# A change to a kernel

A Trainium2 kernel in raw Bass. Each change is traced through the code before it is run; then its result is given, and at the end why.

## The inputs

From the reference program:

~~~python
D_MODEL = 1024
BATCH = 1
SEQ = 1024
DEPTH = 1
D_MIX = D_MODEL
D_SGU = D_MIX // 2
SGU_GROUPS = 4
SGU_GROUP_DIM = D_SGU // SGU_GROUPS
CHUNK = 128
N_HEADS = 8
HEAD_DIM = (D_MIX - D_SGU) // N_HEADS
N_KV_HEADS = 2
GQA_GROUP = N_HEADS // N_KV_HEADS
ROT_DIM = HEAD_DIM // 4
ROPE_THETA = 500000.0
IDX_HEADS = 8
IDX_DIM = 64
TOPK_MAX = 256
Q_BLOCK = 128
D_FF = 4 * D_MODEL
EPS = 1e-6
COL_SIZES = (D_SGU, D_SGU,
             N_HEADS * HEAD_DIM,
             N_KV_HEADS * HEAD_DIM,
             N_KV_HEADS * HEAD_DIM,
             IDX_HEADS * IDX_DIM,
             IDX_DIM,
             IDX_HEADS)
D_IN = sum(COL_SIZES)
_first_inputs = first_inputs
_narrow_inputs = first_inputs
RWKV_WIDTH = D_MODEL // 2
RWKV_HEAD = 64
RWKV_HEADS = RWKV_WIDTH // RWKV_HEAD
DECAY_LORA = 64
AAA_LORA = 64
GATE_LORA = 128
LNX_EPS = 64e-5
DECAY_SCALE = math.exp(-0.5)
SSM_WIDTH = D_MODEL // 2
SSM_GROUP = 16
SSM_GROUPS = SSM_WIDTH // SSM_GROUP
SSM_STATE = 64
def setup_inputs(seed=0):
    out = dict(first_inputs(seed))
    for name, value in second_inputs(seed + 1).items():
        if name != "x":
            out[name + "_2"] = value
    return out
def setup_inputs(seed=0):
    import zlib
    import numpy as np
    out = dict(_drawn_inputs(seed))
    spreads = {}
    factors = {}
    for name, (base, spread) in spreads.items():
        noise = np.random.default_rng([zlib.crc32(name.encode()), seed]).standard_normal(out[name].shape)
        drawn = base * np.exp(spread * noise) if base else spread * noise
        out[name] = __import__('jax').numpy.asarray(drawn.astype(out[name].dtype))
    for name, factor in factors.items():
        out[name] = (out[name] * factor).astype(out[name].dtype)
    return out
~~~

## The kernel

This version passes the check below. Parts that the changes do not touch are left out, as marked.

~~~python
from contextlib import ExitStack
import numpy as np
import concourse.bass as bass
from concourse import mybir
P = 128
S = 1024
D = 1024
HALF = 512
KT = D // P
NT = S // P
D_SGU = 512
HEADS = 8
# ... lines 13 to 18 left out
CH = 64
# ... lines 20 to 22 left out
RING = 4
EPS = 1e-6
LNX_EPS = 64e-5
DECAY_SCALE = float(np.exp(-0.5))
# ... lines 27 to 37 left out
COLS = [
# ... lines 39 to 61 left out
        self.sem = nc.alloc_semaphore(name) if ctx is None else ctx.enter_context(nc.semaphore(name))
# ... lines 63 to 67 left out
        self.sem, self.of, self.base, self.every = of.sem, of, base, every
# ... lines 69 to 72 left out
        self.nc, self.ctx, self.dram = nc, ctx, dram
        self.names, self.shared, self.passing = {}, {}, None
        self.ring_order, self.ring_turn = [], 0
        self.psum = ctx.enter_context(nc.psum_tensor("psum", [P, 8, HALF], F32))
        self.ring = self.sbuf(ctx, "weight_ring", [P, RING, KT * P])
        self.cols = self.sbuf(ctx, "cols", [P, N_COLS])
# ... lines 79 to 82 left out
        self.slab_loaded = [self.flag(f"slab_loaded_{i}") for i in range(RING)]
        self.slab_used = self.flag("slab_used")
        self.slab_high = self.flag("slab_high")
        self.slab_split = self.flag("slab_split")
# ... lines 87 to 102 left out
        self.load_done = self.flag("load_done")
        self.store_done = self.flag("store_done")
    def sbuf(self, ctx, name, shape, dt=F32):
        n = self.names[name] = self.names.get(name, 0) + 1
        return ctx.enter_context(self.nc.sbuf_tensor(name if n == 1 else f"{name}_{n}", shape, dt))
# ... lines 108 to 125 left out
    def stay_busy(self, pe, bank, times):
        for _ in range(times):
            pe.matmul(self.psum[:, bank, 0:P], self.const("ident"), self.const("ident"), start=True, stop=True)
# ... lines 129 to 132 left out
    def col(self, name, t=0, n=1):
        at = COL_AT[name][0] + t
        return self.cols[:, at:at + n]
    def const(self, name):
        at, n = CONST_AT[name]
        return self.consts[:, at:at + n]
# ... lines 139 to 151 left out
    sem, value = chain
# ... lines 153 to 162 left out
    for slot in range(RING):
# ... lines 164 to 167 left out
    weights, cols = after
    for last in range(total - RING, total):
        slot = last % RING
        sp.wait_ge(K.slab_used.sem, used0 + RING + last + 1)
        sp.dma_start(K.ring[:, slot, 0:cols], weights[slot]).then_inc(K.slab_loaded[slot].sem, 16)
def dense(nc, K, weights, n_tiles, kg, kt, rhs, width, step, on="scalar", post=None, parts=None, to_split=None,
          side=None, before=None, store=None, stored=None, start=None):
# ... lines 175 to 178 left out
    used0, accfree0, post0 = K.slab_used.n, K.acc_free.n, K.posted.n
    high0, split0, tile0 = K.slab_high.n, K.slab_split.n, K.tile_split.n
    loaded0 = [s.n for s in K.slab_loaded]
    uses = per // RING
    total = n_tiles * kg
    psum = K.psum
    ahead, after = K.turn_of_ring()
# ... lines 186 to 313 left out
    for slot in range(RING):
# ... lines 315 to 317 left out
def rms_norm(nc, K, ctx, src, tiles, out, gain, bias=None, add=None, size=None, eps="eps",
             side=None, store=None):
# ... lines 320 to 322 left out
        odd = K.sbuf(ctx, "odd_squares", [P, S])
# ... lines 324 to 326 left out
        sq0, used0, root0, scale0, scaled0 = (K.sq_ready.n, K.sq_used.n, K.root_ready.n,
                                              K.scale_ready.n, K.scaled.n)
# ... lines 329 to 425 left out
def opening(nc, K, x, of, cos, sin, room, w_val):
    LATER = 2 * KT
    FIRST_BY_PE, ALTERNATE = KT + 1, 3
    psum = K.psum
    with ExitStack() as ctx:
# ... lines 431 to 433 left out
        part, row, sq = room[:, 0, :], room[0:1, 1, :], room[:, 2:4, :]
# ... lines 435 to 439 left out
        used0, loaded0, load0 = K.slab_used.n + RING, [f.n for f in K.slab_loaded], K.load_done.n
        sq0, sq_used0, root0, dve0, act0, pe0 = (f.n for f in (K.sq_ready, K.sq_used, K.root_ready, K.dve_done,
                                                               K.act_done, K.pe_done))
        _, after = K.turn_of_ring()
        by_pe = [s for s in range(FIRST_BY_PE, LATER) if (s - FIRST_BY_PE) % 2 == 0 or s > FIRST_BY_PE + 2 * (ALTERNATE - 1)]
        by_dve = [s for s in range(LATER) if s not in by_pe]
        at = {}
# ... lines 447 to 453 left out
        with nc.Block() as block:
            @block.sync
            def _(sp):
                sp.dma_start(K.cols[:], K.dram["cols"]).then_inc(K.setup.sem, 16)
# ... lines 458 to 511 left out
            def _(dve):
# ... lines 513 to 525 left out
                def scale(t):
                    dve.wait_ge(K.root_ready.sem, root0 + 2)
                    c.step(dve.tensor_tensor(out=x[:, t, :], in0=x[:, t, :], in1=root, op=ALU.mult))
# ... lines 529 to 555 left out
            def _(act):
# ... lines 557 to 570 left out
                act.activation(root, psum[:, 4:6, :].rearrange("p b f -> p (b f)"), ACT.Ln, scale=1.0 / D,
                               bias=K.col("eps")).then_inc(K.root_ready.sem, 1)
# ... lines 573 to 590 left out
def rotated_product(nc, K, x, parts, rot, cos, sin, room, val, w_idx, w_val):
    N = 10
    weights = K.dram["w_rot"]
    high, low = parts
    psum = K.psum
    used0, loaded0 = K.slab_used.n + RING, [f.n for f in K.slab_loaded]
    ahead, after = K.turn_of_ring()
    assert ahead
    with ExitStack() as ctx:
        w_high = K.sbuf(ctx, "weight_high", [P, 2, KT * P], F32R)
        w_low = K.sbuf(ctx, "weight_low", [P, 2, KT * P], F32R)
# ... lines 602 to 607 left out
        high0, split0, tile0, xhigh0, kept0 = K.slab_high.n, K.slab_split.n, K.tile_split.n, K.tile_high.n, K.acc_free.n + 2
# ... lines 609 to 614 left out
        with nc.Block() as block:
            @block.sync
            def _(sp):
                def load(t):
                    sp.wait_ge(K.slab_split.sem, split0 + t - RING + 1)
                    sp.dma_start(K.ring[:, t % RING, :], weights[t]).then_inc(K.slab_loaded[t % RING].sem, 16)
# ... lines 621 to 632 left out
            def _(pe):
# ... lines 634 to 651 left out
                for t in range(N):
                    pe.wait_ge(K.slab_split.sem, split0 + t + 1)
# ... lines 654 to 670 left out
            def _(act):
                for k in range(KT):
                    round_tile(act, K, k, x, high)
                for t in range(N):
# ... lines 675 to 677 left out
                    act.activation(rot[:, t, :], two(2 * (t % 2)), ACT.Copy).then_inc(K.acc_free.sem, 1)
            @block.vector
            def _(dve):
                def split_w(t):
                    dve.wait_ge(K.slab_loaded[t % RING].sem, loaded0[t % RING] + 16 * (t // RING + 1))
                    if t >= 2:
                        wait_used(dve, t - 2)
                    split(dve, (K.slab_high.sem, high0 + t + 1), K.ring[:, t % RING, :], w_high[:, t % 2, :], w_low[:, t % 2, :]) \
                        .then_inc(K.slab_split.sem, 1)
                def rotate(t):
# ... lines 688 to 692 left out
                    dve.tensor_tensor(out=rot[:, t, :], in0=rot[:, t, :], in1=cos[:], op=ALU.mult).then_inc(times_cos, 1)
# ... lines 694 to 739 left out
SCORED = [7, 6, 5, 4, 3, 2]
SIGNED = 2
HALF_ULP = 2.0 ** -24 * (1 + 2.0 ** -20)
def index_scores(nc, K, rot, w_idx, score, bits):
    QI, KI, BANKS, RELUS = 5, 9, 4, 3
    steps = [(b, h) for b in SCORED for h in range(HEADS)]
    with ExitStack() as ctx:
# ... lines 747 to 749 left out
        psum = K.psum
# ... lines 751 to 754 left out
        with nc.Block() as block:
# ... lines 756 to 790 left out
            def _(pool):
# ... lines 792 to 794 left out
                pool.memset(score[:, 0:score_at(2)], 0.0).then_inc(causal_done, 1)
                pool.wait_ge(causal_done, 1)
                for b in (0, 1):
                    own = score[:, score_at(b) + b * P:score_at(b + 1)]
                    pool.affine_select(out=own, in_=own, pattern=[[-1, P]], compare_op=ALU.is_ge, fill=NEVER,
                                       base=0, channel_multiplier=1).then_inc(causal_done, 1)
                for a, b in enumerate(SCORED):
                    pool.wait_ge(score_added, HEADS * (a + 1))
# ... lines 803 to 812 stand in the diff
    slabs = 2 * RING
    ahead, after = K.turn_of_ring()
    assert ahead
# ... lines 816 to 823 stand in the diff
        below = K.sbuf(ctx, "below_zero", [P, TILES])
        most, side, grow = (K.sbuf(ctx, n, [P, SIGNED]) for n in ("most_less", "side", "to_next"))
        take, sign, test, top = (ints(n, [P, TILES]) for n in ("bit_taken", "sign_bits", "test_bits", "top_bit"))
        step = ints("step_bits", [P, 31, TILES])
        w = K.sbuf(ctx, "w_spatial", [P, 4, P])
        bias = K.sbuf(ctx, "b_spatial", [P, 4, P])
        ms = K.sbuf(ctx, "mean_squares", [P, NT, 4])
        marks = K.sbuf(ctx, "marks", [P, (SCORED[NARROW] + 1) * P])[:]
        mixed = rot[:, 7:9, :].rearrange("p o (b f) -> p (o b) f", b=2)
        gated_squares = [rot[:, o, :] for o in GATED_SQUARES]
        gated_squared = K.sq_ready
        scrap = mixed[:, 0, :]
# ... lines 836 to 846 stand in the diff
                sp.dma_start(w[:], K.dram["w_spatial"]).then_inc(K.load_done.sem, 16)
                sp.dma_start(bias[:], K.dram["b_spatial"].broadcast_to([P, 4, P])).then_inc(K.load_done.sem, 16)
                for s in range(RING, slabs):
                    sp.wait_ge(K.slab_used.sem, used0 + s + 1)
                    sp.dma_start(K.ring[:, s % RING, :], K.dram["w_u"][s - RING]) \
                        .then_inc(K.slab_loaded[s % RING].sem, 16)
# ... lines 853 to 868 stand in the diff
                        for t in range(KT):
                            mm = pe.matmul(K.psum[:, 7, n * KT + t:n * KT + t + 1], zu[:, n, t * P:(t + 1) * P],
# ... lines 871 to 901 stand in the diff
                        pe.matmul(K.psum[:, GATED_SUM + h, :], K.const("ones"), squares[:, h * HALF:(h + 1) * HALF],
# ... lines 903 to 914 stand in the diff
                    act.activation(zu[:, t, :], K.psum[:, 2 * t:2 * t + 2, :].rearrange("p b f -> p (b f)"),
                                   ACT.Gelu_apprx_tanh).then_inc(gate_gelued, 1)
                def square(n):
                    act.wait_ge(token_gelued, n + 1)
                    if n:
                        act.wait_ge(squared, n)
                    for g in range(4):
                        ins = act.activation(scrap[:, g * P:(g + 1) * P], zv[:, n, g * P:(g + 1) * P], ACT.Square,
# ... lines 923 to 930 stand in the diff
                    ins.then_inc(normed, 1)
                def count_signs(i):
                    act.wait_ge(test_made, i + 1)
                    for j in range(SIGNED):
                        b = SCORED[j]
                        if i:
                            act.wait_ge(signs_counted, SIGNED * (i - 1) + j + 1)
# ... lines 938 to 978 stand in the diff
            @block.gpsimd
            def _(pool):
                def fold_narrow(i):
                    b = SCORED[NARROW]
                    pool.wait_ge(test_made, i + 1)
                    pool.tensor_scalar(marks, score[:, score_at(b):score_at(b + 1)], test[:, NARROW:NARROW + 1].bitcast(F32),
                                       None, op0=ALU.is_ge).then_inc(narrow_folded, 1)
                    for n in range(1, FOLDS):
                        width = (b + 1) * P >> n
# ... lines 988 to 998 stand in the diff
                    g, h = m // 2, m % 2
                    pool.wait_ge(mix_biased, m + 1)
                    pool.tensor_tensor(out=zu[:, g, h * HALF:(h + 1) * HALF], in0=mixed[:, m % 4, :],
                                       in1=zu[:, g, h * HALF:(h + 1) * HALF], op=ALU.mult).then_inc(K.pool_done.sem, 1)
# ... lines 1003 to 1012 stand in the diff
                    if m >= 4:
                        dve.wait_ge(K.pool_done.sem, pool0 + m - 3)
                    dve.scalar_tensor_tensor(
                        out=mixed[:, m % 4, :].rearrange("p (n t) -> p n t", n=4),
                        in0=K.psum[:, m, :].rearrange("p (n t) -> p n t", n=4), scalar=K.col("g_sgu_v", g),
                        in1=bias[:, g:g + 1, :].broadcast_to([P, 4, P]), op0=ALU.mult, op1=ALU.add) \
                        .then_inc(mix_biased, 1)
# ... lines 1020 to 1050 left out
                def add_mod_bias():
                    dve.wait_ge(K.pe_done.sem, pe0 + 1)
                    c(dve.tensor_tensor(out=K.mod[:, 16:48], in0=K.psum[:, 7, 0:32], in1=K.col("b_ada", 16, 32),
                                        op=ALU.add))
                    dve.scalar_tensor_tensor(out=K.mod[:, 32:40], in0=K.mod[:, 32:40], scalar=1.0,
                                             in1=K.col("g_pre_ffn", 0, 8), op0=ALU.add, op1=ALU.mult)
                    for first, gain in ((16, "g_post_mix"), (40, "g_post_ffn")):
# ... lines 1058 to 1065 stand in the diff
                c(dve.tensor_scalar(below[:], count[:], TOPK - 0.5, None, op0=ALU.is_lt))
                c(dve.tensor_copy(take[:], below[:]))
# ... lines 1068 to 1079 left out
                c(dve.tensor_tensor(out=step[:], in0=step[:], in1=bits[:, 1, :].unsqueeze(2).broadcast_to(wide),
                                    op=ALU.bitwise_xor))
                tested = next_test(ours, 30, c.n)
                c.wait(next_test(theirs, 30, tested))
                dve.sem_inc(test_made, 1)
# ... lines 1085 to 1097 stand in the diff
                    c.wait(count_folded(i))
                    taken = c.step(dve.scalar_tensor_tensor(out=take[:, ours], in0=count[:, ours], scalar=TOPK - 0.5,
# ... lines 1100 to 1114 left out
                for j in range(SIGNED):
                    count_above(j, found[:, j:j + 1].bitcast(F32), ALU.is_gt)
                c(dve.scalar_tensor_tensor(out=grow[:], in0=found[:, theirs].bitcast(F32), scalar=-HALF_ULP, in1=side[:],
                                           op0=ALU.mult, op1=ALU.mult))
                c(dve.scalar_tensor_tensor(out=grow[:], in0=count[:, theirs], scalar=TOPK - 0.5, in1=grow[:],
                                           op0=ALU.is_ge, op1=ALU.mult))
# ... lines 1121 to 1127 stand in the diff
    K.sq_ready.n += len(GATED_SQUARES)
    mod_made.n += 1
    K.slab_used.n += slabs
    for f in K.slab_loaded:
# ... lines 1132 to 1138 stand in the diff
    steps = [(b, u) for b in order for u in range(HEADS)]
    pairs = len(steps) // 2
    banks = [(i, half) for i, (b, _) in enumerate(steps) for half in range(1 if b < 4 else 2)]
    bank_of = {step: n for n, step in enumerate(banks)}
    last_bank = [max(n for n, (of, _) in enumerate(banks) if of == i) for i in range(len(steps))]
    with ExitStack() as ctx:
# ... lines 1145 to 1149 left out
        low = K.sbuf(ctx, "minus_max", [P, 2, HEADS])
# ... lines 1151 to 1154 left out
        ms = K.sbuf(ctx, "mean_square", [P, 2])
        power = K.sbuf(ctx, "power", [P, 1])
        (logits_ready, logits_masked, exp_done, p_turned, p_copied_even, p_copied_odd, pv_ready, y_evicted, y_by_token,
         sum_inverted, y_made, y_squared, mean_made, inverted, y_scaled, y_turned, y_stored, power_set) = (K.flag(n).sem for n in (
# ... lines 1159 to 1161 left out
        psum = K.psum
        p_copied = (p_copied_even, p_copied_odd)
        gated_squares = turned[:, 1].rearrange("p k g j t -> p (k g j t)")[:, 0:S]
        gated_root = rot[:, 9, :]
        gated_squared, gated_summed, gated_rooted, gated_normed = K.sq_ready, K.sq_used, K.root_ready, K.scaled
# ... lines 1167 to 1187 left out
        with nc.Block() as block:
            @block.gpsimd
            def _(pool):
                pool.memset(power[:], -0.5).then_inc(power_set, 1)
                pool.wait_ge(power_set, 1)
                for a in range(NT):
                    m = ms[:, a % 2:a % 2 + 1]
                    pool.wait_ge(mean_made, a + 1)
                    pool.tensor_tensor(out=m, in0=m, in1=power[:], op=ALU.pow).then_inc(inverted, 1)
            @block.tensor
            def _(pe):
# ... lines 1199 to 1253 left out
                def sum_gated():
                    pe.wait_ge(gated_squared.sem, gated_squared.n + 1)
                    for h in range(2):
                        mm = pe.matmul(psum[:, GATED_SUM + h, :], K.const("ones"), gated_squares[:, h * HALF:(h + 1) * HALF],
                                       start=False, stop=True)
                    mm.then_inc(gated_summed.sem, 1)
# ... lines 1260 to 1268 stand in the diff
                    if p == pairs + 1:
                        for part in range(4):
                            values(NT - 1, part)
# ... lines 1272 to 1277 stand in the diff
                        by_token(NT - 1)
# ... lines 1279 to 1283 left out
            def _(act):
                def exponentials(i):
# ... lines 1286 to 1290 left out
                    act.activation(logit[:, i % COPIES, 0:n], logit[:, i % COPIES, 0:n], ACT.Exp, scale=-1.0,
                                   bias=low[:, a % 2, u:u + 1], accum_out=total[:, a % SUMS, u:u + 1]) \
                        .then_inc(exp_done, 1)
                def evict(a):
                    act.wait_ge(pv_ready, a + 1)
                    act.activation(y_t[:, a % 2, :], psum[:, VALUES + a % 2, :], ACT.Copy).then_inc(y_evicted, 1)
                def mean_square(a):
                    act.wait_ge(y_made, a + 1)
                    if a:
# ... lines 1300 to 1314 stand in the diff
                        act.activation(to, of, ACT.Copy).then_inc(p_copied_odd, 1)
# ... lines 1316 to 1324 left out
            def _(dve):
# ... lines 1326 to 1347 left out
                def mask(i):
# ... lines 1349 to 1355 left out
                    dve.tensor_tensor_reduce(out=logit[:, i % COPIES, 0:n], in0=keys(LOGITS + 2 * (i % 2), n),
                                             in1=never[:, score_at(b):score_at(b + 1)], scale=-HD ** -0.5,
                                             scalar=3.0e38, op0=ALU.add, op1=ALU.min,
                                             accum_out=low[:, a % 2, u:u + 1]).then_inc(logits_masked, 1)
                def divide(a):
                    dve.wait_ge(exp_done, HEADS * (a + 1))
                    dve.reciprocal(total[:, a % SUMS, :], total[:, a % SUMS, :]).then_inc(sum_inverted, 1)
# ... lines 1363 to 1369 left out
                def mean(a):
                    m = ms[:, a % 2:a % 2 + 1]
                    dve.wait_ge(y_squared, a + 1)
                    dve.tensor_scalar(m, m, 1.0 / (HEADS * HD), EPS, op0=ALU.mult, op1=ALU.add).then_inc(mean_made, 1)
                def scale(a):
                    m = ms[:, a % 2:a % 2 + 1]
                    dve.wait_ge(inverted, a + 1)
                    flat = y[:, a % 2].rearrange("p h d -> p (h d)")
                    dve.tensor_scalar(flat, flat, m, None, op0=ALU.mult).then_inc(y_scaled, 1)
# ... lines 1379 to 1385 left out
                def norm_gated(t):
                    dve.wait_ge(gated_rooted.sem, gated_rooted.n + 2)
                    dve.scalar_tensor_tensor(out=gated[:, t, :], in0=gated[:, t, :], scalar=K.col("g_out_sgu", t),
                                             in1=gated_root, op0=ALU.mult, op1=ALU.mult).then_inc(gated_normed.sem, 1)
# ... lines 1390 to 1419 left out
def mix_and_ffn(nc, K, x_twin, room_twin, hid_twin, weights, x_from, w_up, w_down, gain, bias, first, x_dram, kept, out=None):
    OUTS, MIX, PAIRS, STEPS = 4, 2 * KT, FT // 2, 56
    SLOTS, REC = 6, 7 * HALF
    x_kept, p1_kept_dram, hid_dram, s2_dram = kept
    ahead, after = K.turn_of_ring()
# ... lines 1425 to 1427 left out
    psum = K.psum
    ones = K.const("ones")
    used0, loaded0 = K.slab_used.n + RING, [f.n for f in K.slab_loaded]
# ... lines 1431 to 1434 left out
    if first:
        SQUARES = [("PE", KT), ("DVE", KT), ("DVE", OUTS), ("DVE", OUTS), ("DVE", OUTS), ("DVE", KT), ("PE", OUTS), ("PE", KT)]
        X2_0, X2_1, Y_0A, Y_1A, Y_1B, X3_1, Y_0E, X3_0 = range(8)
    else:
        SQUARES = [("DVE", OUTS), ("DVE", OUTS), ("DVE", OUTS), ("PE", OUTS)]
# ... lines 1440 to 1458 left out
    HID_SLOT = {"p7": 0, "p65": 1, "p3": 3, "p1": 4, "p4": 5, "p2": 6}
# ... lines 1460 to 1465 left out
    with ExitStack() as ctx:
        pairs, pairs_operand = K.twin(ctx, "h_half", [P, 2 * KT * HALF])
        parts, parts_operand = K.twin(ctx, "weight_parts", [P, 4 * KT * P])
# ... lines 1469 to 1484 left out
        def term(buf, plain_buf, i):
            low = slice((8 * i + 4) * HALF, (8 * i + 8) * HALF)
# ... lines 1487 to 1505 left out
        rounded0, split0, load0 = pair_rounded.n + MIX, pair_split.n + MIX, K.load_done.n
# ... lines 1507 to 1575 left out
        def w_high(n):
            return parts_operand[:, (n % 2) * KT * P:(n % 2 + 1) * KT * P]
        def w_low(n):
# ... lines 1579 to 1584 left out
        with nc.Block() as block:
            @block.sync
            def _(sp):
                def load(n):
                    slot = n % RING
# ... lines 1590 to 1896 left out
                def square(j, of):
                    if taken_first(j) is not None:
                        wait_taken(act, taken_first(j))
                    act.activation(sq_at(j), of, ACT.Square).then_inc(sq_made.sem, 1)
# ... lines 1901 to 2621 left out
ALPHA, RHO, BETA, KAPPA, BETA_END, KAPPA_END, V_PART, N_PARTS = 0, 1, 2, 3, 4, 5, 6, 7
SHIFT_ORDER = (13, 12) + tuple(first + j for j in range(WT) for first in (0, 4, 8))
def shift_and_features(nc, K, normed, h, parts, parts_dram, decay_dram, gate_dram, mag, s5_dram):
    dram = K.dram
    high, low = parts
    gate, bonus = h[:, 0:WT, :], h[:, WT:2 * WT, :]
    N = SHIFT_TILES + GATE_TILES
    psum = K.psum
    used0, loaded0 = K.slab_used.n + RING, [f.n for f in K.slab_loaded]
    high0, split0, tile0, xhigh0 = K.slab_high.n, K.slab_split.n, K.tile_split.n, K.tile_high.n
    free0, mixed0, load0 = K.acc_free.n + 2, K.posted.n + 2, K.load_done.n
    pe_sem, act_sem, dve_sem = K.pe_done.sem, K.act_done.sem, K.dve_done.sem
    pe0, act0, dve0 = K.pe_done.n, K.act_done.n, K.dve_done.n
    ahead, after = K.turn_of_ring()
# ... lines 2636 to 2653 left out
    with ExitStack() as ctx:
        def buf(name, shape):
            return K.sbuf(ctx, name, list(shape))
        w_high = K.sbuf(ctx, "weight_high", [P, 2, KT * P], F32R)
        w_low = K.sbuf(ctx, "weight_low", [P, 2, KT * P], F32R)
# ... lines 2659 to 2664 left out
        kk, norm, k_mod, b, run, tmp, rate, a, e0, e1 = (feature[:, n] for n in range(10))
        M, B = SSM_TILES, BLOCK
# ... lines 2667 to 2682 left out
        power = rest[:, 3 * M * 16 + 2 * M * PW:3 * M * 16 + 2 * M * PW + 20 * M].rearrange("p (o m s) -> p o m s", o=2, m=10)
# ... lines 2684 to 2745 left out
                    done(("kk", j, g), dve.tensor_scalar(kk[:, g, :], k, K.col("k_k", j), None, op0=ALU.mult))
# ... lines 2747 to 2753 left out
                    done(("before", j, g), dve.tensor_tensor(out=tmp[:, g, :], in0=run[:, g, :], in1=rate[:, g, :],
                                                             op=ALU.subtract))
# ... lines 2756 to 3088 left out
                    pe.wait_ge(act_sem, act_at["square", j, g])
# ... lines 3090 to 3174 left out
                def square(j, g):
                    act.wait_ge(dve_sem, dve_at["kk", j, g])
                    if j:
                        act.wait_ge(dve_sem, dve_at["beta_end", j - 1, g])
                        act.wait_ge(early[g].sem, early0[g] + EARLY * j)
                    done(("square", j, g), act.activation(norm[:, g, :], kk[:, g, :], ACT.Square))
                def exps(j, g):
                    act.wait_ge(dve_sem, dve_at["before", j, g])
# ... lines 3183 to 3256 left out
def rwkv_chunks(nc, K, parts_dram, con, decay, y, bonus, gate, room, more_room, u_tokens, u_dram):
    H, LEVELS = HEADS, 4
# ... lines 3259 to 3279 left out
        parts = room.rearrange("p a s -> p (a s)")[:, 0:2 * N_PARTS * W2] \
# ... lines 3281 to 3284 left out
        low = buf("a_low", (P, H, CH))
# ... lines 3286 to 3302 left out
        scale = buf("y_scale", (P, W2))
# ... lines 3304 to 3306 left out
        psum = K.psum
# ... lines 3308 to 3316 left out
        def tokens(n):
            return slice(n * P, (n + 1) * P)
# ... lines 3319 to 3614 left out
                def square(n):
                    act.wait_ge(centred, n + 1)
                    if n:
                        act.wait_ge(var_ready, n)
                    act.activation(sq[:].rearrange("p (j t) -> p j t", j=WT), y[:, :, tokens(n)], ACT.Square) \
                        .then_inc(squared, 1)
# ... lines 3621 to 3838 left out
PW = BLOCK + 1
def u2_tokens(nc, K, parts, room, con, decay, decay_dram):
    high, low = parts
    used0, loaded0 = K.slab_used.n, [f.n for f in K.slab_loaded]
    ahead, after = K.turn_of_ring()
# ... lines 3844 to 3846 left out
        w_high = K.sbuf(ctx, "u_weight_high", [P, WT, KT * P], F32R)
        K.sbuf(ctx, "table_under_way", [P, 7, S])
        w_low = K.sbuf(ctx, "u_weight_low", [P, WT, KT * P], F32R)
        gates_stored = [K.shared_flag(f"gate_stored_{g}") for g in ("even", "odd")]
        table_stored = K.shared_flag("s5_table_stored")
        load0 = K.load_done.n
        stage = room[:, 0:WT, :].rearrange("p t (n m c) -> p (t n) m c", m=BLOCK, c=16)
        high0, split0, ready0, copied0 = K.slab_high.n, K.slab_split.n, K.pe_done.n, K.act_done.n
# ... lines 3855 to 3908 left out
def rwkv_output(nc, K, out, y, parts, g_a, gate_dram, s5, s5_dram, u_dram):
# ... lines 3910 to 3913 left out
    high, low = parts
    psum = K.psum
    used0, loaded0 = K.slab_used.n + RING, [f.n for f in K.slab_loaded]
    high0, split0, tile0, xhigh0 = K.slab_high.n, K.slab_split.n, K.tile_split.n, K.tile_high.n
    free0, gated0, load0, pool0 = K.acc_free.n + 2, K.posted.n + 2, K.load_done.n, K.pool_done.n
    ahead, after = K.turn_of_ring()
    assert ahead
    LOADS = 2 + 2 * B
    with ExitStack() as ctx:
        w_high = K.sbuf(ctx, "weight_high", [P, 2, WT * P], F32R)
        w_low = K.sbuf(ctx, "weight_low", [P, 2, WT * P], F32R)
# ... lines 3925 to 3930 left out
        with nc.Block() as block:
# ... lines 3932 to 3958 left out
            def _(pe):
                K.stay_busy(pe, 7, 4)
                for n in range(N):
# ... lines 3962 to 3964 left out
                    for k in range(WT):
                        if n == 0:
                            pe.wait_ge(K.tile_split.sem, tile0 + k + 1)
                        cols = slice(k * P, (k + 1) * P)
# ... lines 3969 to 4010 left out
    psum = K.psum
# ... lines 4012 to 4021 left out
        at = {}
# ... lines 4023 to 4166 left out
def combine(nc, K, ya, yb, ys, gate, gate_dram):
    dram = K.dram
    with ExitStack() as ctx:
        stage = K.sbuf(ctx, "sigmoid", [P, 2, 2, HALF])
        gated, mixed = K.flag("glu_gated"), K.flag("glu_mixed")
        def bias(t, half):
            return K.cols[:, bass.ds(t + COL_AT["b_glu"][0] + half * KT, 1)]
        parts = K.pair(ctx, "ys", [P, WT, S])
# ... lines 4175 to 4189 left out
def build(nc, dram):
    with ExitStack() as ctx:
        K = Core(nc, ctx, dram)
        full, narrow = KT * P, WT * P
        K.ring_order = [
            (dram["w_ada"], full), (dram["w_rot"], full), (dram["w_v"], full),
            (dram["w_out"], full), ([dram["w_shift"][t] for t in SHIFT_ORDER], full), (dram["w_u2"], full),
            (dram["w_rwkv_proj"], narrow), (dram["w_glu"][0:KT], narrow), (dram["w_glu"][KT:2 * KT], narrow),
            (dram["w_out2"], full),
        ]
        K.passing = []
        x_t = dram["x"].rearrange("(t p) s -> p t s", p=P)
        merged, merged_operand = K.twin(ctx, "merged", [P, KT, S])
        with ExitStack() as proj:
            rot = K.sbuf(proj, "q_k_qi_ki", [P, 10, S])
            val = K.sbuf(proj, "values", [P, NT, P])
            w_idx = K.sbuf(proj, "w_idx", [P, NT, HEADS])
# ... lines 4207 to 4214 stand in the diff
                    cos = K.sbuf(angles, "cos", [P, S])
                    sin = K.sbuf(angles, "sin", [P, S])
                    w_val = K.sbuf(angles, "w_val", [P, KT, 136])
# ... lines 4218 to 4224 stand in the diff
        kept = [[nc.dram_tensor(f"{name}_{n}", shape, F32).ap() for name, shape in (
# ... lines 4226 to 4248 left out
        with ExitStack() as sm:
            y = K.sbuf(sm, "y", [P, WT, S])
            with ExitStack() as rw:
                M = SSM_TILES
# ... lines 4253 to 4274 left out
def slabs(w, kt):
# ... lines 4276 to 4289 left out
        at, n = CONST_AT[name]
# ... lines 4291 to 4303 left out
def lay_out(x):
# ... lines 4305 to 4324 left out
    cols = np.concatenate([columns(vec[name]) for name, _ in COLS], axis=1)
# ... lines 4326 to 4344 left out
        at = R_AT[name][0] + i * m.shape[1]
# ... lines 4346 to 4388 left out
~~~

## The check

Each version is built for the chip and then run in the instruction-level simulator with its race detector on. The run must end, and the outputs must be finite and agree with the reference within bounds. A version can fail by a data race, a semaphore race, a deadlock, NaN or inf, wrong values, a read of memory that it has not written, or a refusal by the build. The simulator fills memory that was never written with NaN and refuses most reads of bytes that still belong to an earlier tile.

## Change 1, to the kernel above

~~~diff
--- before.py
+++ after.py
@@ -803,10 +803,10 @@
                     own = score[:, score_at(b) + b * P:score_at(b + 1)]
                     pool.affine_select(out=own, in_=own, pattern=[[-1, P]], compare_op=ALU.is_ge, fill=FAR,
                                        base=0, channel_multiplier=1).then_inc(causal_done, 1)
-GATED_SQUARES, GATED_SUM = (5, 6, 9), 4
-def select_and_gate(nc, K, parts, zu, zv, score, bits, rot, found):
-    high, low = parts
-    PER, TILES = 2, len(SCORED)
+GATED_SQUARES, GATED_SUM = (5, 6, 9), 0
+def select_and_gate(nc, K, merged, score, bits, rot, found):
+    zu = merged[:, 0:4, :]
+    TILES = len(SCORED)
     NARROW, FOLDS = TILES - 1, 4
     LEFT = (SCORED[NARROW] + 1) * P >> (FOLDS - 1)
     ours, theirs = slice(SIGNED, TILES), slice(0, SIGNED)
@@ -816,8 +816,12 @@
     with ExitStack() as ctx:
         def ints(name, shape):
             return K.sbuf(ctx, name, shape, I32)
-        w_high = K.sbuf(ctx, "weight_high", [P, 2, KT * P], F32R)
-        w_low = K.sbuf(ctx, "weight_low", [P, 2, KT * P], F32R)
+        zv_high = K.sbuf(ctx, "gate_tokens_over_h_high", [P, KT, HALF])
+        lower = K.sbuf(ctx, "h_lower", [P, 4, S])
+        low = K.sbuf(ctx, "h_low_kept", [P, 4, S])
+        high, zv = zv_high[:].rearrange("p (t a) f -> p t (a f)", a=2), zv_high
+        x = [lower[:, k, :] for k in range(4)] + [merged[:, k, :] for k in range(4, KT)]
+        power = K.sbuf(ctx, "minus_half", [P, 1])
         above = K.sbuf(ctx, "above", [P, 2, S], mybir.dt.uint8)
         signs = K.sbuf(ctx, "signs", [P, SIGNED, S], mybir.dt.bfloat16)
         count = K.sbuf(ctx, "count", [P, TILES])
@@ -836,11 +840,10 @@
         used0, loaded0, load0 = K.slab_used.n, [f.n for f in K.slab_loaded], K.load_done.n
         pool0, pe0 = K.pool_done.n, K.pe_done.n
         mod_made = K.shared_flag("mod_added")
-        (slab_split, token_gelued, gate_gelued, squared, root_made, inverted, normed, mask_made, mix_ready,
+        (h_made, token_ready, token_gelued, gate_gelued, squared, mean_made, power_set, inverted, normed, mask_made, mix_ready,
          mix_biased, test_made, signs_counted, narrow_folded) = (K.flag(n).sem for n in (
-             "gate_slab_split", "token_gelued", "gate_gelued", "gate_squared", "gate_root",
+             "h_lower_made", "token_ready", "token_gelued", "gate_gelued", "gate_squared", "gate_mean", "minus_half_set",
              "gate_inverted", "gate_normed", "gate_mask_made", "mix_ready", "mix_biased", "test_made", "signs_counted", "narrow_folded"))
-        slab_high, high0 = K.slab_high.sem, K.slab_high.n
         with nc.Block() as block:
             @block.sync
             def _(sp):
@@ -853,16 +856,25 @@
                 prefetch(sp, K, after, used0, slabs)
             @block.tensor
             def _(pe):
-                for s in range(RING):
-                    pe.wait_ge(slab_split, s + 1)
-                    for kk in range(PER):
-                        k, cols = s * PER + kk, slice(kk * D_SGU, (kk + 1) * D_SGU)
-                        for n in range(NT):
-                            at = slice(n * P, (n + 1) * P)
-                            for m, (x, v) in enumerate(((high, w_high), (high, w_low), (low, w_high))):
-                                mm = pe.matmul(K.psum[:, n, :], x[:, k, at], v[:, s % 2, cols],
-                                               start=(k == 0 and m == 0), stop=(k == KT - 1 and m == 2))
-                    mm.then_inc(K.slab_used.sem, 1)
+                def tokens(n, ks, first, last):
+                    for k in ks:
+                        slot, odd = k // 2, k % 2
+                        if n == 0:
+                            pe.wait_ge(K.slab_loaded[slot].sem, loaded0[slot] + 16)
+                            if k < 4:
+                                pe.wait_ge(h_made, k + 1)
+                        mm = pe.matmul(K.psum[:, n, :], x[k][:, n * P:(n + 1) * P],
+                                       K.ring[:, slot, odd * D_SGU:(odd + 1) * D_SGU], start=(k == first), stop=(k == last))
+                        if n == NT - 1 and odd:
+                            mm.then_inc(K.slab_used.sem, 1)
+                        elif k == last:
+                            mm.then_inc(token_ready, 1)
+                for n in range(4):
+                    tokens(n, range(4, KT), 4, 3)
+                for n in range(4):
+                    tokens(n, range(4), 4, 3)
+                for n in range(4, NT):
+                    tokens(n, range(KT), 0, KT - 1)
                 def sum_mod():
                     pe.wait_ge(token_gelued, NT)
                     for n in range(4):
@@ -871,31 +883,28 @@
                                            K.const("ones")[:, 0:1], start=True, stop=True)
                     mm.then_inc(K.pe_done.sem, 1)
                 for t in range(4):
-                    s = RING + t
                     if t == 1:
                         sum_mod()
-                    pe.wait_ge(slab_split, s + 1)
+                    pe.wait_ge(K.slab_loaded[t].sem, loaded0[t] + 32)
                     pe.wait_ge(token_gelued, 2 * t + 2)
                     if t == 3:
                         pe.wait_ge(mod_made.sem, mod_made.n + 1)
                     for k in range(KT):
-                        at = slice(k * P, (k + 1) * P)
-                        for m, (v, x) in enumerate(((w_high, high), (w_high, low), (w_low, high))):
-                            for h in range(2):
-                                mm = pe.matmul(K.psum[:, 2 * t + h, :], v[:, s % 2, at],
-                                               x[:, k, h * HALF:(h + 1) * HALF],
-                                               start=(k == 0 and m == 0), stop=(k == KT - 1 and m == 2))
+                        for h in range(2):
+                            mm = pe.matmul(K.psum[:, 2 * t + h, :], K.ring[:, t, k * P:(k + 1) * P],
+                                           x[k][:, h * HALF:(h + 1) * HALF], start=(k == 0), stop=(k == KT - 1))
                     mm.then_inc(K.slab_used.sem, 1)
                 pe.wait_ge(mask_made, 1)
-                pe.wait_ge(normed, NT)
                 for m in range(8):
                     g, h = m // 2, m % 2
+                    pe.wait_ge(normed, NT // 2 if m == 0 else NT)
                     pe.wait_ge(gate_gelued, m // 2 + 1)
                     for q in range(4):
                         mm = pe.matmul(K.psum[:, m, q * P:(q + 1) * P], zv[:, h * 4 + q, g * P:(g + 1) * P], w[:, g, :],
                                        start=True, stop=True)
                     mm.then_inc(mix_ready, 1)
-                pe.wait_ge(mix_biased, 2 * len(GATED_SQUARES))
+                pe.wait_ge(mix_biased, 4)
+                K.stay_busy(pe, 0, 16)
                 for t, squares in enumerate(gated_squares):
                     pe.wait_ge(gated_squared.sem, gated_squared.n + t + 1)
                     for h in range(2):
@@ -903,12 +912,6 @@
                                   start=(t == 0), stop=False)
             @block.scalar
             def _(act):
-                def split_high(s):
-                    slot = s % RING
-                    if s >= 2:
-                        act.wait_ge(K.slab_used.sem, used0 + RING + s - 1)
-                    act.wait_ge(K.slab_loaded[slot].sem, loaded0[slot] + 16 * (s // RING + 1))
-                    act.activation(w_high[:, s % 2, :], K.ring[:, slot, :], ACT.Copy).then_inc(slab_high, 1)
                 def gelu_gate(t):
                     act.wait_ge(K.slab_used.sem, used0 + RING + RING + t + 1)
                     act.wait_ge(K.pe_done.sem, pe0 + 1)
@@ -923,8 +926,13 @@
                                              accum_out=ms[:, n, g:g + 1])
                     ins.then_inc(squared, 1)
                 def gelu(n):
+                    if n < NT - 1:
+                        act.wait_ge(token_ready, n + 1)
+                    else:
+                        act.wait_ge(K.slab_used.sem, used0 + RING + RING)
                     act.activation(zv[:, n, :], K.psum[:, n, :], ACT.Gelu_apprx_tanh).then_inc(token_gelued, 1)
                 def scale(n):
+                    act.wait_ge(inverted, 1)
                     for g in range(4):
                         z = zv[:, n, g * P:(g + 1) * P]
                         ins = act.activation(z, z, ACT.Copy, scale=ms[:, n, g:g + 1])
@@ -938,41 +946,19 @@
                         act.activation(signs[:, j, 0:(b + 1) * P], score[:, score_at(b):score_at(b + 1)], ACT.Sign,
                                        scale=side[:, j:j + 1], bias=test[:, j:j + 1].bitcast(F32),
                                        accum_out=count[:, j:j + 1]).then_inc(signs_counted, 1)
-                split_high(0)
-                split_high(1)
+                GELUS, SQUARES = (2, 4, 9, 12), (3, 5, 6, 7, 10, 11, 13, 14)
+                SCALES, GATES = (17, 18, 19, 21, 22, 23, 25, 26), (16, 20, 24, 27)
                 for i in range(31):
                     count_signs(i)
-                    if i == 1:
-                        split_high(2)
-                    if i == 4:
-                        split_high(3)
-                    if i == 6:
-                        split_high(4)
-                    if i == 8:
-                        act.wait_ge(K.slab_used.sem, used0 + RING + RING)
-                        for n in range(4):
-                            gelu(n)
-                    if i == 9:
-                        for n in range(4, NT):
-                            gelu(n)
-                    if i == 10:
-                        split_high(5)
-                    if 10 <= i < 18:
-                        square(i - 10)
-                    if i in (14, 17):
-                        gelu_gate((i - 14) // 3)
-                    if i in (15, 18):
-                        split_high(6 + (i - 15) // 3)
-                    if i == 18:
-                        act.wait_ge(squared, NT)
-                        act.activation(ms[:], ms[:], ACT.Sqrt, scale=1.0 / P, bias=K.col("eps")).then_inc(root_made, 1)
-                    if 20 <= i < 24:
-                        if i == 20:
-                            act.wait_ge(inverted, 1)
-                        scale(2 * (i - 20))
-                        scale(2 * (i - 20) + 1)
-                    if i in (24, 25):
-                        gelu_gate(i - 22)
+                    if i in GELUS:
+                        gelu(2 * GELUS.index(i))
+                        gelu(2 * GELUS.index(i) + 1)
+                    if i in SQUARES:
+                        square(SQUARES.index(i))
+                    if i in SCALES:
+                        scale(SCALES.index(i))
+                    if i in GATES:
+                        gelu_gate(GATES.index(i))
                 for t, squares in enumerate(gated_squares):
                     act.wait_ge(K.pool_done.sem, pool0 + 2 * t + 2)
                     act.activation(squares, zu[:, t, :], ACT.Square).then_inc(gated_squared.sem, 1)
@@ -988,11 +974,25 @@
                         pool.wait_ge(narrow_folded, FOLDS * i + n)
                         pool.tensor_tensor(out=marks[:, 0:width], in0=marks[:, 0:width], in1=marks[:, width:2 * width],
                                            op=ALU.add).then_inc(narrow_folded, 1)
-                pool.wait_ge(K.load_done.sem, load0 + 32)
-                pool.tensor_tensor(out=w[:], in0=w[:], in1=K.const("t_ge_s").unsqueeze(1).broadcast_to([P, 4, P]),
+                pool.memset(power[:], -0.5).then_inc(power_set, 1)
+                for k in range(4):
+                    pool.tensor_tensor(out=lower[:, k, :], in0=high[:, k, :], in1=low[:, k, :], op=ALU.add).then_inc(h_made, 1)
+                def mask_w():
+                    pool.wait_ge(K.load_done.sem, load0 + 32)
+                    pool.tensor_tensor(out=w[:], in0=w[:], in1=K.const("t_ge_s").unsqueeze(1).broadcast_to([P, 4, P]),
                                    op=ALU.mult).then_inc(mask_made, 1)
                 for i in range(30):
                     fold_narrow(i)
+                    if i == 3:
+                        mask_w()
+                    if i == 15:
+                        means = ms[:].rearrange("p n g -> p (n g)")
+                        pool.wait_ge(squared, NT)
+                        pool.tensor_scalar(means, means, 1.0 / P, EPS, op0=ALU.mult, op1=ALU.add).then_inc(mean_made, 1)
+                        pool.wait_ge(mean_made, 1)
+                        pool.wait_ge(power_set, 1)
+                        pool.tensor_tensor(out=means, in0=means, in1=power[:].broadcast_to([P, 4 * NT]), op=ALU.pow) \
+                            .then_inc(inverted, 1)
                 for m in range(8):
                     if m == 2:
                         fold_narrow(30)
@@ -1003,10 +1003,6 @@
             @block.vector
             def _(dve):
                 c = Chain(dve, K.dve_done)
-                def split_low(s):
-                    dve.wait_ge(slab_high, high0 + s + 1)
-                    dve.tensor_tensor(out=w_low[:, s % 2, :], in0=K.ring[:, s % RING, :],
-                                      in1=w_high[:, s % 2, :].bitcast(F32), op=ALU.subtract).then_inc(slab_split, 1)
                 def add_bias(m):
                     g = m // 2
                     dve.wait_ge(mix_ready, m + 1)
@@ -1058,8 +1054,6 @@
                         ins = dve.tensor_tensor(out=K.mod[:, first:first + 8], in0=K.mod[:, first:first + 8],
                                                 in1=K.col(gain, 0, 8), op=ALU.mult)
                     ins.then_inc(mod_made.sem, 1)
-                split_low(0)
-                split_low(1)
                 for j in range(TILES):
                     count_above(j, 0.0)
                 c.wait()
@@ -1085,13 +1079,8 @@
                 for i in range(31):
                     bit = 30 - i
                     count_tests(i, tested)
-                    if i in (2, 5, 7, 11, 16, 19):
-                        split_low(2 + (2, 5, 7, 11, 16, 19).index(i))
                     if i == 18:
                         add_mod_bias()
-                    if i == 20:
-                        dve.wait_ge(root_made, 1)
-                        dve.reciprocal(ms[:], ms[:]).then_inc(inverted, 1)
                     if i in (28, 29, 30):
                         add_bias(2 * (i - 28))
                         add_bias(2 * (i - 28) + 1)
@@ -1121,7 +1110,6 @@
                 c(dve.tensor_tensor(out=found[:, theirs].bitcast(F32), in0=found[:, theirs].bitcast(F32), in1=grow[:],
                                     op=ALU.add))
                 K.dve_done.n = c.n
-    K.slab_high.n += slabs
     K.load_done.n += 32
     K.pool_done.n += 8
     K.pe_done.n += 1
@@ -1132,7 +1120,7 @@
         f.n += 32
 def attend(nc, K, rot, val, never, found, out, gated):
     Q, KK = 0, 4
-    LOGITS, TURNED, VALUES = 0, 4, 6
+    LOGITS, TURNED, VALUES = 4, 2, 0
     COPIES, SUMS = 4, 4
     order = [1] + SCORED + [0]
     GATED = (42, 44, 46, 50)
@@ -1260,9 +1248,9 @@
                 for p in range(pairs + 5):
                     if p < pairs:
                         logits(p)
-                    if p == 0:
-                        sum_gated()
-                    if p == 1:
+                    if p < 4:
+                        K.stay_busy(pe, LOGITS + 1, 3)
+                    if p == 6:
                         pe.wait_ge(gated_rooted.sem, gated_rooted.n + 1)
                     if 6 <= p < pairs + 2:
                         values((p - 6) // 4, (p - 6) % 4)
@@ -1272,6 +1260,8 @@
                     if 1 <= p <= pairs:
                         turn(2 * p - 2)
                         turn(2 * p - 1)
+                    if p == 1:
+                        sum_gated()
                     if 10 <= p <= pairs + 2 and p % 4 == 2:
                         by_token((p - 10) // 4)
                     if p == pairs + 2:
@@ -1300,15 +1290,18 @@
                         act.wait_ge(y_squared, a)
                     act.activation(scrap[:], y[:, a % 2].rearrange("p h d -> p (h d)"), ACT.Square,
                                    accum_out=ms[:, a % 2:a % 2 + 1]).then_inc(y_squared, 1)
+                def root_gated():
+                    act.wait_ge(gated_summed.sem, gated_summed.n + 1)
+                    act.activation(gated_root, psum[:, GATED_SUM:GATED_SUM + 2, :].rearrange("p b f -> p (b f)"), ACT.Ln,
+                                   scale=1.0 / D_SGU, bias=K.col("eps")).then_inc(gated_rooted.sem, 1)
+                    act.wait_ge(gated_rooted.sem, gated_rooted.n + 1)
+                    act.activation(gated_root, gated_root, ACT.Exp, scale=-0.5).then_inc(gated_rooted.sem, 1)
                 act.activation(gated_squares, gated[:, 3, :], ACT.Square).then_inc(gated_squared.sem, 1)
-                act.wait_ge(gated_summed.sem, gated_summed.n + 1)
-                act.activation(gated_root, psum[:, GATED_SUM:GATED_SUM + 2, :].rearrange("p b f -> p (b f)"), ACT.Ln,
-                               scale=1.0 / D_SGU, bias=K.col("eps")).then_inc(gated_rooted.sem, 1)
-                act.wait_ge(gated_rooted.sem, gated_rooted.n + 1)
-                act.activation(gated_root, gated_root, ACT.Exp, scale=-0.5).then_inc(gated_rooted.sem, 1)
                 for i in range(len(steps) + 8):
                     if i < len(steps):
                         exponentials(i)
+                    if i == 7:
+                        root_gated()
                     for n in copies_of(i - 2, 1):
                         to, of = turned_bank(n)
                         wait_turned(act, n)
@@ -4207,8 +4200,6 @@
             score = K.sbuf(proj, "score", [P, score_at(NT)])
             bits = K.sbuf(proj, "bit_table", [P, 2, 31], I32)
             found = K.sbuf(proj, "found_bits", [P, len(SCORED)], I32)
-            zu = merged[:, 0:4, :]
-            zv = merged[:, 4:8, :].rearrange("p t (a f) -> p (t a) f", f=D_SGU)
             with ExitStack() as inner:
                 parts = K.pair(inner, "h", [P, KT, S])
                 with ExitStack() as angles:
@@ -4218,7 +4209,7 @@
                     opening(nc, K, merged, x_t, cos, sin, rot, w_val[:])
                     rotated_product(nc, K, merged, parts, rot, cos, sin, score, val, w_idx, w_val)
                 index_scores(nc, K, rot, w_idx, score, bits)
-                select_and_gate(nc, K, parts, zu, zv, score, bits, rot, found)
+            select_and_gate(nc, K, merged, score, bits, rot, found)
             attend(nc, K, rot, val, score, found, merged[:, 4:8, :], merged[:, 0:4, :])
         K.clear_passing()
         x3 = nc.dram_tensor("x3", (P, KT, S), F32).ap()
~~~

### Trace

1. Hunks, in order.
   - Signature: `GATED_SUM` 4→0; `zu` comes from `merged`; `parts` and `zv` are dropped.
   - Buffers: `w_high`/`w_low` go; `zv_high`, `lower`, `low`, `power` arrive; `x` lists `lower` 0..3 and `merged` 4..7.
   - Flags: `h_made`, `token_ready`, `mean_made`, `power_set` replace the split and root flags.
   - PE: token products in plain fp32 from `K.ring`; gate products likewise; `normed` wait halved for m=0; `mix_biased` wait 6→4; `stay_busy` on bank 0.
   - ACT: `split_high` removed; gelus, squares, scales and gates rescheduled.
   - Pool: `lower` sums, `mask_w` at i=3, mean and power at i=15.
   - DVE: `split_low` and the reciprocal removed.
   - `attend`: LOGITS 4, TURNED 2, VALUES 0; busy matmuls in bank 5; `sum_gated` at p=1; `root_gated` at i=7; the rooted wait at p=6.
   - `build`: `select_and_gate` is called after `inner` closes.

2. Who writes `high` and `low`? No line writes `zv_high` or `low` before `pool.tensor_tensor(out=lower[:, k, :], in0=high[:, k, :], in1=low[:, k, :]...)`. Their contents must be the bytes of `h`, freed when `inner` closes. `h` was the first allocation of `inner`, straight after `found`; the new function's first allocations now follow `found` too. Each half of `h` takes 8·1024·4 = 32 KiB. `zv_high` (8·512·4 = 16 KiB) lands on high rows 0..3, `lower` (16 KiB) on high rows 4..7, and `low` on low rows 0..3, if `K.pair` lays high before low with nothing ahead. `K.pair` is left out. The names `gate_tokens_over_h_high` and `h_low_kept` describe that overlay, and the view `"p (t a) f -> p t (a f)"` gives rows 0..3 of 1024 exactly.

3. Would the simulator refuse this read? The bytes were written, by the rounding and subtraction in `rotated_product`, so they are not NaN fill. These are raw `nc.sbuf_tensor` handles; closing one emits no printed instruction, and nothing printed overwrites the bytes to be read before the Pool reads them. Whether the simulator ties bytes to a handle's lifetime is not shown, so this remains the main risk.

4. Is `merged` the right source for k=4..7 and wrong for 0..3? `sum_mod` reads `zu[:, n, t * P:(t + 1) * P]` with only `token_gelued` waited, so rows 0..3 already hold other data on entry. Rows 4..7 were the former `zv`, first written inside this block, and hold the scaled x of `opening` unless hidden lines alter them. Reconstructing only four rows fits.

5. Token products. For n=0 the PE visits k=4..7 (slots 2, 3), each waiting `loaded0[slot] + 16`, with start at k=4. It does n=1..3 likewise, then k=0..3 for n=0..3 with `h_made` 1..4, stopping at k=3. Banks 0..3 hold separate open groups, so no start clears another. For n=4..7, k runs 0..7. `token_ready` rises at n=0..6, seven times. At n=7, k=1,3,5,7 raise `slab_used` four times, for slots 0..3. `gelu(7)` waits `used0 + RING + RING`, the fourth. SP's `used0 + s + 1` for s=4 needs used0+5, the first. The counts agree.

6. May `gelu(0)` overwrite `high` while the Pool still reads it? The first `token_ready` follows the PE's `h_made` 4, hence all four sums. The `lower` writes fall on old high rows 4..7, whose readers ended in earlier blocks. That overlap is ordered.

7. Gate products wait `loaded0[t] + 32`, the second load of slot t, and `token_gelued` 2t+2, so banks 2t and 2t+1 are evacuated. They read `lower` and `merged` 4..7, never `zv_high`. `gelu_gate` writes `zu` after `pe_done`, when `sum_mod` has read it; t=3 still waits `mod_made` before touching bank 7.

8. ACT schedule. Gelus at i=2,4,9,12 finish tokens 0–1, 2–3, 4–5, 6–7; squares at 3,5,6,7,10,11,13,14 need at most those. After i=14, `squared` is 8. Pool i=15 waits 8, computes the mean, waits `mean_made` 1 and `power_set` 1, and raises `inverted`. Scales start at 17 and end at 26. Gates run at 16, 20, 24, 27; gate 0 needs `pe_done`, whose PE prerequisites are eight gelus. Gate 3 needs `mod_made`, made by DVE at i=18. No cycle appears.

9. The removed DVE reciprocal leaves with `root_made`; mean-plus-EPS raised to `-0.5` equals the old result. `attend` uses the same Pool `pow` form. Pool operands are all SBUF, so PSUM is not touched.

10. Mix: m=0 reads `zv` 0..3, and `normed` 4 covers them; m=1 asks for 8. `mixed[:, 0]` doubles as square scrap, but `add_bias(0)` follows `mix_ready`, then `normed`, then `squared`. Bank 0 is reused by `stay_busy` after `mix_biased` 4, when DVE has finished banks 0..3. The gated group then starts in banks 0 and 1 and stays open, while banks 4..7 may still be read by DVE: disjoint banks.

11. `attend`: logits use 4..7, turned 2..3, values 0..1. The open sum in 0..1 must survive until `sum_gated` at p=1. Before that only logits, busy bank 5 and turned banks are printed as written. For p<4 the steps are i=0..7, all b=1, 256 columns, so bank 5 has no reader; b=7 takes it at p=4 in PE order.

12. Deadlock at p=6? `values` waits `gated_rooted`, raised by ACT at i=7 after `gated_summed` from PE p=1. ACT needs logits through step 7, issued at p=3, and turn results already queued. Exponential 8 for p=5's turn comes after the root, which needs nothing later. No cycle there.

13. `gated_squares` sits in `turned[:, 1]`. If that half is chosen by a%2 (copy targets left out), its first copy follows the turn of step 8 at p=5, later on the PE than `sum_gated`; the Trainium skill's TensorE page states that matmuls complete in program order. `gated_root` in `rot[:, 9]` overwrites squares read in the preceding block.

14. Space: two 32 KiB halves and 16 KiB of weight parts give way to 48 KiB, so it shrinks. Fp32 products replace split ones, and `high + low` restores x within rounding.

15. No printed line breaks an order, count or bank. The riskiest access is the unwritten-by-name read of `high` and `low`. The allocation order of step 2 closes it for contents, with `K.pair` unseen; a handle-based refusal (G) would be the first failure. The forecast is a pass, with that reservation.

Verdict before the run: it passes the check (chance of passing: 66 in 100).

### Result

The version read memory that it had not written, or went out of bounds.

~~~text
RuntimeError: Attempt to read data for sbuf tensor gate_tokens_over_h_high (id: 29) accessed memory that's potentially conflicting with
  - h_high (line 107, 
~~~

## Trying a fix

Step 3 named this risk and step 15 rested on it: `gate_tokens_over_h_high` (id 29) is read as `high` while its bytes belong to `h_high`, the closed `K.pair`; the message is cut there. `low` repeats it. The repair reads the live pair and then sums into four idle rows of `rot`.

~~~diff
--- before.py
+++ after.py
@@ -805,5 +805,6 @@
                                        base=0, channel_multiplier=1).then_inc(causal_done, 1)
 GATED_SQUARES, GATED_SUM = (5, 6, 9), 0
-def select_and_gate(nc, K, merged, score, bits, rot, found):
+def select_and_gate(nc, K, parts, merged, score, bits, rot, found):
+    high, low = parts
     zu = merged[:, 0:4, :]
     TILES = len(SCORED)
@@ -817,9 +818,7 @@
         def ints(name, shape):
             return K.sbuf(ctx, name, shape, I32)
-        zv_high = K.sbuf(ctx, "gate_tokens_over_h_high", [P, KT, HALF])
-        lower = K.sbuf(ctx, "h_lower", [P, 4, S])
-        low = K.sbuf(ctx, "h_low_kept", [P, 4, S])
-        high, zv = zv_high[:].rearrange("p (t a) f -> p t (a f)", a=2), zv_high
-        x = [lower[:, k, :] for k in range(4)] + [merged[:, k, :] for k in range(4, KT)]
+        zv = K.sbuf(ctx, "gate_tokens", [P, NT, D_SGU])
+        lower = [rot[:, o, :] for o in (5, 6, 8, 9)]
+        x = lower + [merged[:, k, :] for k in range(4, KT)]
         power = K.sbuf(ctx, "minus_half", [P, 1])
         above = K.sbuf(ctx, "above", [P, 2, S], mybir.dt.uint8)
@@ -977,5 +976,6 @@
                 pool.memset(power[:], -0.5).then_inc(power_set, 1)
                 for k in range(4):
-                    pool.tensor_tensor(out=lower[:, k, :], in0=high[:, k, :], in1=low[:, k, :], op=ALU.add).then_inc(h_made, 1)
+                    pool.tensor_tensor(out=lower[k], in0=high[:, k, :].bitcast(F32), in1=low[:, k, :].bitcast(F32),
+                                       op=ALU.add).then_inc(h_made, 1)
                 def mask_w():
                     pool.wait_ge(K.load_done.sem, load0 + 32)
@@ -4210,5 +4210,5 @@
                     rotated_product(nc, K, merged, parts, rot, cos, sin, score, val, w_idx, w_val)
                 index_scores(nc, K, rot, w_idx, score, bits)
-            select_and_gate(nc, K, merged, score, bits, rot, found)
+                select_and_gate(nc, K, parts, merged, score, bits, rot, found)
             attend(nc, K, rot, val, score, found, merged[:, 4:8, :], merged[:, 0:4, :])
         K.clear_passing()
~~~

The sums now read `h` through its own open handles. `zv` takes 16 KiB, as much as the removed `w_high` and `w_low`; only the small `power` is extra. Rows 5, 6, 8 and 9 of `rot` are next written behind `mix_ready`, after every product that reads them; `scrap` stays in row 7. Left-out lines that use these rows or rows 4 to 7 of `merged`, and faults in `attend` hidden so far, are the remaining risk. Chance of passing: 77 in 100.

The patched version passed the check.

The run confirms that the refusal is gone and the outputs agree; it was not run on a chip. The patch cures the fault: each half of `h` is read under its own open handle. It gives up the early close of `inner`, so both 32 KiB halves stay allocated, and the overlay of `zv` and `lower` on them. That the four rows of `rot` are idle rests partly on left-out lines.

## Why change 1 failed

The deciding rule is the check's: the simulator refuses most reads of bytes that still belong to an earlier tile, and the result shows that raw `nc.sbuf_tensor` handles fall under it. Before the change the call stood inside `inner` and its matmuls read `high, low = parts`, the handles under which `h` was written.

On a chip (not run) the reads would likely fetch the same `h` values, if the new tensors sit where the names say, because nothing printed overwrites them first. Placement by `K.pair` is not printed, so harm there is unlikely but not excluded.

The trace in hindsight. Step 3 asked the deciding question and left it: "Whether the simulator ties bytes to a handle's lifetime is not shown". The check had stated the refusal, worded for tiles, and step 2 had supplied the facts to apply it to. Step 15 limited its claim that the allocation order "closes it for contents" to the contents and kept the refusal as a reservation, yet it forecast a pass. Matching addresses do not give a new tensor ownership of old bytes, so that forecast was wrong. The assumption was that raw `nc.sbuf_tensor` handles might escape that rule.

Step 13 does not close the `gated_squares` reuse by itself: the PE order cited also needs the copy to wait on the turn, and the body of `wait_turned` is left out. The patched version leaves those lines as they were and passed. Steps 5 and 8 recount correctly: four `slab_used` increments for the token products, seven of `token_ready`, and `squared` at eight.

To carry over. When a change moves a reader past the scope of the tensor it reads and reaches the data through a newly allocated tensor at the same address, check that the read uses the handle that was written; this checker refuses most such reads otherwise, even where the bytes agree.
